# A change to a kernel

A Trainium2 kernel in Tile for eight cores. Each change is traced through the code before it is run; then its result is given, and at the end why.

## The inputs

From the reference program:

~~~python
D_MODEL = 1024
BATCH = 1
SEQ = 512
DEPTH = 1
D_FF = 2816
FOX_HEADS = 8
FOX_HEAD_DIM = 64
FOX_WIDTH = FOX_HEADS * FOX_HEAD_DIM
Q_BLOCK = 128
GLA_HEADS = 4
GLA_DK = 64
GLA_DV = 128
GLA_KEY_WIDTH = GLA_HEADS * GLA_DK
GLA_VAL_WIDTH = GLA_HEADS * GLA_DV
GLA_GATE_RANK = 16
GLA_TAU = 16.0
GLA_CHUNK = 64
NORM_EPS = 1e-6
IN_SPLITS = [FOX_WIDTH, FOX_WIDTH, FOX_WIDTH, FOX_HEADS,
             GLA_KEY_WIDTH, GLA_KEY_WIDTH, GLA_VAL_WIDTH, GLA_GATE_RANK, GLA_VAL_WIDTH,
             D_MODEL, D_MODEL]
D_IN = sum(IN_SPLITS)
IN_OFFSETS = [sum(IN_SPLITS[:i + 1]) for i in range(len(IN_SPLITS) - 1)]
kernel_name = "hybrid_fox_gla_gated_macaron"
_drawn_inputs = setup_float32
def setup_float32(seed: int = 0) -> dict:
    key = jax.random.key(0)
    ks = jax.random.split(key, 24)
    L = DEPTH
    def w(k, shape, fan_in):
        return jax.random.normal(k, shape, jnp.float32) * fan_in ** -0.5
    def gain(k, n):
        return 1.0 + 0.05 * jax.random.normal(k, (L, n), jnp.float32)
    return {
        "x": jax.random.normal(ks[0], (BATCH, SEQ, D_MODEL), jnp.float32),
        "ffn1_pre_g": gain(ks[1], D_MODEL),
        "ffn1_w_gate": w(ks[2], (L, D_MODEL, D_FF), D_MODEL),
        "ffn1_w_up": w(ks[3], (L, D_MODEL, D_FF), D_MODEL),
        "ffn1_w_down": w(ks[4], (L, D_FF, D_MODEL), D_FF),
        "ffn1_post_g": gain(ks[5], D_MODEL),
        "mix_pre_g": gain(ks[6], D_MODEL),
        "w_in": w(ks[7], (L, D_MODEL, D_IN), D_MODEL),
        "b_forget": 0.1 * jax.random.normal(ks[8], (L, FOX_HEADS), jnp.float32),
        "w_alpha_up": w(ks[9], (L, GLA_GATE_RANK, GLA_KEY_WIDTH), GLA_GATE_RANK),
        "b_alpha": 0.1 * jax.random.normal(ks[10], (L, GLA_KEY_WIDTH), jnp.float32),
        "gla_norm_g": gain(ks[11], GLA_VAL_WIDTH),
        "w_branch_fox": w(ks[12], (L, FOX_WIDTH, D_MODEL), FOX_WIDTH),
        "w_branch_gla": w(ks[13], (L, GLA_VAL_WIDTH, D_MODEL), GLA_VAL_WIDTH),
        "w_out": w(ks[14], (L, D_MODEL, D_MODEL), D_MODEL),
        "mix_post_g": gain(ks[15], D_MODEL),
        "ffn2_pre_g": gain(ks[16], D_MODEL),
        "ffn2_w_gate": w(ks[17], (L, D_MODEL, D_FF), D_MODEL),
        "ffn2_w_up": w(ks[18], (L, D_MODEL, D_FF), D_MODEL),
        "ffn2_w_down": w(ks[19], (L, D_FF, D_MODEL), D_FF),
        "ffn2_post_g": gain(ks[20], D_MODEL),
    }
def setup_float32(seed=0):
    import zlib
    import numpy as np
    out = dict(_drawn_inputs(seed))
    spreads = {}
    factors = {'ffn2_post_g': 3.743}
    for name, (base, spread) in spreads.items():
        noise = np.random.default_rng([zlib.crc32(name.encode()), seed]).standard_normal(out[name].shape)
        drawn = base * np.exp(spread * noise) if base else spread * noise
        out[name] = __import__('jax').numpy.asarray(drawn.astype(out[name].dtype))
    for name, factor in factors.items():
        out[name] = (out[name] * factor).astype(out[name].dtype)
    return out
def setup_inputs():
    return {k: jnp.asarray(v).astype(jnp.bfloat16) for k, v in setup_float32(0).items()}
~~~

## The kernel

This version passes the check below. Parts that the changes do not touch are left out, as marked.

~~~python
from concourse import mybir
import concourse.bass as bass
AF = mybir.ActivationFunctionType
OP = mybir.AluOpType
AX = mybir.AxisListType
BF = mybir.dt.bfloat16
F32 = mybir.dt.float32
CORES = ("core_a", "core_b", "hbm")
EPS = 1e-6
class Tap:
    def __init__(self, eng):
        self.eng, self.last = eng, None
    def __getattr__(self, name):
        def call(*args, **kw):
            self.last = getattr(self.eng, name)(*args, **kw)
            return self.last
        return call
def input_shard_spec():
    return {
        "ffn1_w_gate": (None, None, CORES),
        "ffn1_w_up": (None, None, CORES),
        "ffn1_w_down": (None, CORES, None),
        "ffn2_w_gate": (None, None, CORES),
        "ffn2_w_up": (None, None, CORES),
        "ffn2_w_down": (None, CORES, None),
        "w_branch_fox": (None, None, CORES),
        "w_branch_gla": (None, None, CORES),
    }
ORDER = """
a02 a00 a02 a00 a00 a02 a02 a01 a00 a00 a02 a00 a01 a01 a02 a01 a01 a11 a01 A0 A0 A0 A0 A0 a11 A0 A0 A0 A0 A0 A0 Lv k A0 A0 A0 A0 A0 A0 A0 A0 A0 a10
Lg A0 d a10 six a12 a11 Lo a10 t0 a12 a11 t0 a10 Lv a11 a10 a10 a10 a12 Lv a11 a11 a12 a10 a12 a12 t0 a11 a12 a12 t0 t0 A1 A1 t0 A1 t0 t0 A1 A1 A1 A1
A1 A1 t0 A1 A1 t0 A1 t0 A1 A1 A1 A1 A1 A1 A1 t0 A1 t0 t0 A1 t1 d t0 t1 t1 Lf t1 t0 t1 t1 t1 Lo P0 t1 P0 t1 t1 P0 P0 P0 t1 P0 t1 P0 P0 t1 t1 P0 P0 Lg
P0 t1 P0 v0 P0 t1 v0 r0 P0 Lf v0 v0 Lb G0 G0 G0 c0 G0 r0 y0 Lo c0 r0 y0 x0 P1 x0 G0 G0 G0 P1 Lb y0 G0 G0 x0 P1 P1 x0 P1 r1 G0 P1 P1 y0 G0 x0 G0 G0 P1
y0 G0 y0 G0 r0 P1 P1 y0 g0 G0 P1 G0 P1 G0 G0 G0 x0 x0 P1 g0 G0 c1 G0 P1 G0 G1 G0 F0 g0 v1 G0 G1 G0 F0 v1 G1 v1 x1 G1 c1 o0 G1 v1 y1 G1 G1 Lo x1 g0 r1
G1 g1 G1 G1 y1 G1 g0 g0 G1 G1 R0 y1 G1 G1 R0 G1 g1 R0 x1 R0 G1 y1 R0 r1 G1 y1 Lf G1 x1 G1 y1 G1 r1 G1 y1 G1 G1 x1 G1 u0 x1 g1 u0 x1 u0 u0 F1 d d u0 u0
G1 u0 F1 o1 u0 g1 u0 u0 g1 u0 u0 d d u0 g1 d w0 d u0 R1 R1 w0 d R1 d d u0 R1 b00 R1 b00 u1 u1 b01 u1 u1 b02 b01 b00 b00 b00 b01 u1 Lf u1 u1 b02 b00
b01 u1 b02 b01 b00 b01 b02 b02 b01 b00 u1 u1 u1 b01 b02 B0 B0 b02 B0 b02 u1 u1 u1 B0 B0 B0 B0 B0 B0 B0 B0 u1 B0 B0 B0 w1 B0 B0 B0 B0 B0 B0 w1 b10 b11
f0 w0 b10 b12 f0 b11 b11 b10 f0 b10 B0 f0 b11 b10 b11 f0 f0 b10 b11 f0 b12 f0 b11 f0 f0 b12 b10 b12 b12 b12 b10 b11 f0 B1 B1 b12 B1 f0 f0 b12 B1 B1 B1
B1 B1 f0 B1 B1 B1 B1 B1 B1 B1 B1 B1 B1 B1 B1 f1 w1 B1 d d f1 s0 f1 f1 f1 f1 f1 s0 f1 f1 f1 f1 f1 f1 f1 f1 s1 s1
"""
def kernel(tc, ins, outs):
    nc = tc.nc
    out = outs[0]
    RG = [list(range(8))]
    PE, ACT, DVE, POOL, SP = nc.tensor, nc.scalar, Tap(nc.vector), nc.gpsimd, nc.sync
    pid = nc.sync.partition_id()
    pida = nc.scalar.partition_id()
    H = 2
    SIX = "natural_log_exp_and_others"
    with (
        tc.sbuf_pool(name="const", bufs=1) as cp,
        tc.sbuf_pool(name="xch", bufs=1) as xp,
        tc.sbuf_pool(name="work", bufs=2) as wp,
        tc.psum_pool(name="psum", bufs=1) as pp,
        tc.manual_schedule(),
    ):
        def mm_psum(name):
            return pp.tile([128, 512], F32, name=name, tag="mm", bufs=4)
        def at_psum(name, dt=F32):
            return pp.tile([128, 512 if dt == F32 else 1024], dt, name=name, tag="at", bufs=2)
        def sm_psum(name, dt=F32):
            return pp.tile([128, 512 if dt == F32 else 1024], dt, name=name, tag="sm", bufs=2)
        def after(dma, ins):
            tc.add_manual_dep(dma.ins, ins.ins.name, mybir.DependencyInfo(mybir.DependencyClass.Sync, mybir.DependencyReason.DATA), reason="load order")
        def xb(name, n=256):
            return [xp.tile([128, 8, n], BF, name=f"{name}{h}") for h in range(H)]
        xg, ug, og, vg, fg, yr = xb("xg"), xb("ug"), xb("og"), xb("vg"), xb("fg"), xb("yr", 32)
        r1 = [xb(f"r1{i}", 128) for i in range(2)]
        r2 = [xb(f"r2{i}", 128) for i in range(2)]
        rg = xp.tile([128, 8, 32], F32, name="rg")
        shared = [rg] + xg + ug + og + vg + fg + yr + r1[0] + r1[1] + r2[0] + r2[1]
        xs = cp.tile([64, 1024], BF, name="xs")
        for h, (eng, c) in enumerate(((SP, pid), (ACT, pida))):
            eng.dma_start(out=xs[h * 32:(h + 1) * 32, :], in_=ins["x"][0, bass.ds(c * 32 + h * 256, 32), :])
        def ffn_tiles(n):
            return (cp.tile([128, 8, 352], BF, name=f"wg{n}"), cp.tile([128, 8, 352], BF, name=f"wu{n}"), cp.tile([128, 3, 1024], BF, name=f"wd{n}"))
        ffn1 = ffn2 = ffn_tiles(1)
        def load_d(n, w):
            return [SP.dma_start(out=w[2][:, 0:2, :], in_=ins[f"ffn{n}_w_down"][0, 0:256, :].rearrange("(j p) d -> p j d", p=128)),
                    SP.dma_start(out=w[2][0:96, 2, :], in_=ins[f"ffn{n}_w_down"][0, 256:352, :])]
        gain0 = cp.tile([8, 128], BF, name="gain0")
        POOL.dma_start(out=gain0[:], in_=ins["ffn1_pre_g"][0].rearrange("(k p) -> k p", p=128))
        SP.dma_start(out=ffn1[0][:], in_=ins["ffn1_w_gate"][0].rearrange("(k p) f -> p k f", p=128))
        ACT.preload_act_table_set(SIX)
        GN = ["ffn1_post_g", "mix_pre_g", "mix_post_g", "ffn2_pre_g", "ffn2_post_g"]
        gains = cp.tile([40, 128], BF, name="gains")
        zb = cp.tile([128, 1], BF, name="zb")
        gn = cp.tile([64, 1], BF, name="gn")
        wa = cp.tile([128, 64], BF, name="wa")
        hp = (pid // 2) * 64
        ident = cp.tile([128, 128], BF, name="ident")
        ones = cp.tile([128, 128], BF, name="ones")
        zeros = cp.tile([128, 256], BF, name="zeros")
        cmask = cp.tile([128, 128], BF, name="cmask")
        warm = cp.tile([128, 512], BF, name="warm")
        gmask = cp.tile([128, 64], F32, name="gmask")
        rmask = cp.tile([128, 256], F32, name="rmask")
        eps = cp.tile([128, 1], F32, name="eps")
        wz = cp.tile([128, 128], F32, name="wz")
        onesf = cp.tile([64, 128], F32, name="onesf")
        w1 = cp.tile([128, 8, 640], BF, name="w1")
        wv = cp.tile([128, 8, 192], BF, name="wv")
        POOL.memset(zeros[:], 0.0)
        POOL.memset(ones[:], 1.0)
        POOL.memset(ident[:], 0.0)
        POOL.affine_select(out=ident[:], in_=ident[:], compare_op=OP.not_equal, fill=1.0, base=0, pattern=[[-1, 128]], channel_multiplier=1)
        POOL.memset(eps[:], EPS)
        POOL.memset(warm[:], 0.25)
        POOL.memset(onesf[:], 1.0)
        G = cp.tile([128, 6, 8], F32, name="G")
        def gain(i):
            return G[:, i, :].unsqueeze(2).to_broadcast([128, 8, 32])
        def kt(ap):
            return ap.rearrange("p (k j) -> p k j", k=8)
        def late_consts():
# ... lines 116 to 132 left out
        kT = cp.tile([128, 512], BF, name="kT")
        vS = cp.tile([128, 4, 192], BF, name="vS")
        cb = cp.tile([128, 512], F32, name="cb")
        Sf = [cp.tile([128, 128], F32, name=f"Sf{i}") for i in range(9)]
        Sb = [cp.tile([128, 128], BF, name=f"Sb{i}") for i in range(9)]
        qis = [cp.tile([128, 256], BF, name=f"qi{i}") for i in range(H)]
        ats = [cp.tile([128, 2, 128], BF, name=f"at{i}") for i in range(H)]
        cinit = cp.tile([128, 1], F32, name="cinit")
        zbf = cp.tile([128, 1], F32, name="zbf")
        gnf = cp.tile([64, 1], F32, name="gnf")
        h0 = [cp.tile([128, 256], F32, name=f"h0_{h}") for h in range(H)]
        h1 = [cp.tile([128, 256], F32, name=f"h1_{h}") for h in range(H)]
        h2 = [cp.tile([128, 256], F32, name=f"h2_{h}") for h in range(H)]
        h2t = [cp.tile([128, 256], F32, name=f"h2t_{h}") for h in range(H)]
        with tc.collective(replica_groups=RG, shared_outs=[t[:] for t in shared], sems=22) as cc:
            sems = iter(cc.sems)
            marks = {}
            def gather(dst, src):
                s = next(sems)
                inc = cc.remote_dma_broadcast_einops(dst, src, remote_sem=s, repeat="R p f -> S p R f")
                cc.wait_inc(s, inc, acquire=[dst])
            def a2a(dst, src):
                s = next(sems)
                inc = cc.remote_dma_broadcast_einops(dst, src, remote_sem=s, rearrange="R p S f -> S p R f")
                cc.wait_inc(s, inc, acquire=[dst])
            def spin(n):
                ps = mm_psum("spin")
                for _ in range(n):
                    PE.matmul(ps[:], ident[:], warm[:], start=True, stop=True)
            ss = wp.tile([64, 1], F32, name="ss", tag="ss")
            junk = wp.tile([64, 1024], BF, name="junk", tag="junk", bufs=1)
            ACT.activation(junk[:], xs[:], AF.Square, accum_out=ss[:])
            pgt = sm_psum("pgt", BF)
            PE.transpose(pgt[:, 0:8], gain0[:], ident[0:8, 0:8])
            px = at_psum("px", BF)
            for k in range(8):
                PE.transpose(px[:, k * 64:(k + 1) * 64], xs[:, k * 128:(k + 1) * 128], ident[0:64, 0:64])
            pxv = px[:, 0:512].rearrange("p (k j) -> p k j", k=8)
            DVE.tensor_copy(G[:, 0, :], pgt[:, 0:8])
            ux = [wp.tile([128, 256], BF, name=f"ux{h}", tag="u") for h in range(H)]
            marks["x0"] = DVE.tensor_tensor(kt(ux[0][:]), pxv[:, :, 0:32], gain(0), OP.mult)
            gather(xg[0][:], ux[0][:])
            rx = wp.tile([64, 1], F32, name="rx", tag="rx")
            ACT.activation(rx[:], ss[:], AF.Ln, scale=1.0 / 1024, bias=eps[0:64])
            marks["rx"] = ACT.activation(rx[:], rx[:], AF.Exp, scale=-0.5)
            after(SP.dma_start(out=ffn1[1][:], in_=ins["ffn1_w_up"][0].rearrange("(k p) f -> p k f", p=128)), marks["rx"])
            for i, n in enumerate(GN):
                SP.dma_start(out=gains[i * 8:(i + 1) * 8, :], in_=ins[n][0].rearrange("(k p) -> k p", p=128))
            small = [
                (zb[0:64, :], ins["b_forget"][0, bass.ds(pid, 1)].unsqueeze(0).to_broadcast([64, 1])),
                (zb[64:128, :], ins["b_alpha"][0, bass.ds(hp, 64)].unsqueeze(1)),
                (gn[:], ins["gla_norm_g"][0, bass.ds(pid * 64, 64)].unsqueeze(1)),
                (wa[96:112, :], ins["w_alpha_up"][0, :, bass.ds(hp, 64)]),
            ]
            for d, i in small:
                SP.dma_start(out=d, in_=i)
            hx = wp.tile([128, 256], F32, name="hx", tag="hg")
            dx = wp.tile([64, 64], F32, name="dx", tag="dx")
            DVE.tensor_scalar(dx[:], ident[0:64, 0:64], rx[:], None, OP.mult)
            spin(4)
            prx = sm_psum("prx")
            PE.matmul(prx[:, 0:64], onesf[:], dx[:], start=True, stop=True)
            spin(2)
            rsx = wp.tile([128, 32], F32, name="rsx", tag="rsx", bufs=1)
            DVE.tensor_copy(rsx[:], prx[:, 0:32])
            gather(rg[:], rsx[:])
            DVE.tensor_tensor(kt(hx[:]), pxv[:, :, 32:64], gain(0), OP.mult)
            marks["x1"] = DVE.tensor_tensor(kt(ux[1][:]), kt(hx[:]), prx[:, 32:64].unsqueeze(1).to_broadcast([128, 8, 32]), OP.mult)
            gather(xg[1][:], ux[1][:])
            ACT.preload_act_table_set("silu_and_others")
            for h in range(H):
                DVE.tensor_copy(kt(h0[h][:]), pxv[:, :, h * 32:(h + 1) * 32])
            late_consts()
            def small_consts():
                pg2 = sm_psum("pg2", BF)
                PE.transpose(pg2[:, 0:40], gains[:], ident[0:40, 0:40])
                DVE.tensor_copy(G[:, 1:6, :].rearrange("p i k -> p (i k)"), pg2[:, 0:40])
                DVE.tensor_scalar(G[:, 1, :], G[:, 1, :], 0.5, None, OP.mult)
                DVE.tensor_scalar(G[:, 5, :], G[:, 5, :], 0.5, None, OP.mult)
                DVE.tensor_copy(wz[96:112, 64:128], wa[96:112, :])
                DVE.tensor_copy(zbf[:], zb[:])
                DVE.tensor_copy(gnf[:], gn[:])
                yield
            for d in load_d(1, ffn1):
                after(d, marks["x1"])
            win = ins["w_in"][0].rearrange("(k p) f -> p k f", p=128)
            def load_w(lst, mark):
                for dst, col, n in lst:
                    d = SP.dma_start(out=dst, in_=win[:, :, 2568:2584] if col is None else win[:, :, bass.ds(col, n)])
                    if mark is not None:
                        after(d, mark)
            load_w((
                (w1[:, :, 256:320], pid * 64 + 2584, 64),
                (w1[:, :, 320:321], pid + 1536, 1),
                (w1[:, :, 352:368], None, 16),
                (w1[:, :, 0:64], pid * 64, 64),
                (w1[:, :, 64:128], hp + 1544, 64),
                (w1[:, :, 128:192], pid * 64 + 512, 64),
                (w1[:, :, 192:256], hp + 1800, 64),
            ), None)
            def mm8(ps, w, c0, m, g, off=0):
                for k in range(8):
                    PE.matmul(ps[0:m, off:off + 256].rearrange("p (r j) -> p r j", r=8), w[:, k, c0:c0 + m],
                              g[:, :, k * 32:(k + 1) * 32], start=k == 0, stop=k == 7)
            hTs = {}
            def ffn_chunk(g, w, h, nm, j, native):
                m = 128 if j < 2 else 96
                if (nm, h) not in hTs:
                    hTs[nm, h] = wp.tile([128, 3, 256], BF, name=f"hT{nm}{h}", tag="hT")
                hT = hTs[nm, h]
                pg = mm_psum(f"g{nm}{h}{j}")
                mm8(pg, w[0], j * 128, m, g)
                yield
                s = wp.tile([128, 256], F32, name=f"s{nm}{h}{j}", tag="silu_s", bufs=3)
                rv = rg[:].rearrange("p r j -> p (r j)")
                if native:
                    DVE.tensor_tensor(s[0:m], pg[0:m, 0:256], rv[0:m], OP.mult)
                else:
                    t = wp.tile([128, 256], F32, name=f"t{nm}{h}{j}", tag="silu_t", bufs=3)
                    DVE.tensor_scalar(t[0:m], pg[0:m, 0:256], -44.0, None, OP.max)
                yield
                pu = mm_psum(f"u{nm}{h}{j}")
                mm8(pu, w[1], j * 128, m, g)
                yield
                if native:
                    ACT.activation(s[0:m], s[0:m], AF.Silu)
                    yield
                    DVE.tensor_tensor(s[0:m], s[0:m], rv[0:m], OP.mult)
                    yield
                else:
                    for i, kw in enumerate((dict(scale=-1.0), dict(bias=1.0), dict(scale=-1.0))):
                        ACT.activation(s[0:m], (s if i else t)[0:m], AF.Ln if i == 1 else AF.Exp, **kw)
                        yield
                    DVE.tensor_tensor(s[0:m], t[0:m], s[0:m], OP.mult)
                    yield
                DVE.tensor_tensor(hT[0:m, j, :], s[0:m], pu[0:m, 0:256], OP.mult)
                yield
            def ffn_down(w, h, dst, nm):
                wd, hT = w[2], hTs[nm, h]
                src = [wp.tile([128, 8, 128], BF, name=f"src{nm}{h}{i}", tag=f"rs_src{i}") for i in range(2)]
                pd = {}
                def part(k, js):
                    if k not in pd:
                        pd[k] = mm_psum(f"d{nm}{h}{k}")
                    for j in js:
                        m = 128 if j < 2 else 96
                        PE.matmul(pd[k][:, 0:256], wd[0:m, j, k * 128:(k + 1) * 128], hT[0:m, j, :], start=j == 0, stop=j == 2)
                for k in range(3):
                    part(k, (0, 1))
                    yield
                for k in range(8):
                    part(k, (2,) if k < 3 else (0, 1, 2))
                    yield
                    ov = src[k // 4][:, :, (k % 4) * 32:(k % 4 + 1) * 32]
                    iv = pd[k][:, 0:256].rearrange("p (s j) -> p s j", s=8)
                    marks[f"{nm}{h}{k}"] = ACT.activation(ov, iv, AF.Copy) if k % 2 == 0 else DVE.tensor_copy(ov, iv)
                    yield
                    if k % 4 == 3:
                        a2a(dst[k // 4][h][:], src[k // 4][:])
                        yield
            def fold(r, h, nm):
                if h == 0:
                    f = wp.tile([128, 256], F32, name=f"fold{nm}{h}", tag="fold", bufs=1)
# ... lines 296 to 304 left out
            def ssq(src, nm):
                sq = wp.tile([128, 256], BF, name=f"sq_{nm}", tag="sq", bufs=3)
                ACT.activation(sq[:], src, AF.Square)
                return sq
            def msum(sq, nm):
# ... lines 310 to 313 left out
                rs = wp.tile([128, 32], F32, name=f"rs_{nm}", tag="rs")
# ... lines 315 to 319 left out
            def norms(ps, h_old, gpost, h_new, gpre, nm, dst):
                sq = ssq(ps, f"{nm}p")
                yield
                hg = wp.tile([128, 256], F32, name=f"pg_{nm}", tag="hg")
                DVE.tensor_tensor(kt(hg[:]), kt(ps), gain(gpost), OP.mult)
                yield
                rs = yield from msum(sq, f"{nm}p")
                DVE.tensor_tensor(kt(hg[:]), kt(hg[:]), rs, OP.mult)
                yield
                DVE.tensor_tensor(h_new, hg[:], h_old, OP.add)
                yield
                sq = ssq(h_new, f"{nm}q")
                yield
                hg = wp.tile([128, 256], F32, name=f"hg_{nm}", tag="hg")
                DVE.tensor_tensor(kt(hg[:]), kt(h_new), gain(gpre), OP.mult)
                yield
                rs = yield from msum(sq, f"{nm}q")
                u = wp.tile([128, 256], BF, name=f"u_{nm}", tag="u")
                marks[f"u{nm}"] = DVE.tensor_tensor(kt(u[:]), kt(hg[:]), rs, OP.mult)
                yield
                gather(dst, u[:])
                yield
            def tok1(h):
                for ps in fold(r1, h, "a"):
                    yield
                yield from norms(ps[:, 0:256], h0[h][:], 1, h1[h][:], 2, f"a{h}", ug[h][:])
            def tok2(h):
                pm = sm_psum(f"pm{h}")
                for k in range(8):
                    for R in range(8):
                        PE.matmul(pm[:, k * 32:(k + 1) * 32], wo[:, R, k * 128:(k + 1) * 128], yr[h][:, R, :], start=R == 0, stop=R == 7)
                yield
                yield from norms(pm[:, 0:256], h1[h][:], 3, h2[h][:], 4, f"b{h}", vg[h][:])
            def sigmoid(t, p, n, nm, M, key):
                s = M[key] = wp.tile([128, n], BF, name=f"sg_s{nm}", tag=f"sg_s{n}")
                for i, kw in enumerate((dict(scale=-1.0), dict(bias=1.0), dict(scale=-1.0))):
                    d = s if i == 2 else wp.tile([128, n], F32, name=f"sg_e{nm}", tag=f"sg_e{n}", bufs=1) if i == 0 else d
                    ACT.activation(d[0:p], t[0:p] if i == 0 else e[0:p], AF.Ln if i == 1 else AF.Exp, **kw)
                    e = d
                    yield
            mix = [{} for _ in range(H)]
            def proj(h):
# ... lines 362 to 365 left out
                fa = wp.tile([128, 256], F32, name=f"fa{h}", tag="fa", bufs=1)
                ACT.activation(fa[64:112], p3[64:112, 0:256], AF.Copy)
                yield
                xr = M["xr"] = wp.tile([64, 256], F32, name=f"xr{h}", tag="xr")
# ... lines 370 to 374 left out
                qT = M["qT"] = wp.tile([128, 256], BF, name=f"qT{h}", tag="qT")
# ... lines 376 to 383 left out
                z = wp.tile([128, 256], F32, name=f"z{h}", tag="z", bufs=1)
                la = wp.tile([128, 256], F32, name=f"la{h}", tag="la", bufs=1)
# ... lines 386 to 395 left out
                bc = M["bc"] = wp.tile([128, 256], F32, name=f"bc{h}", tag="bc")
# ... lines 397 to 401 left out
            def fox_bias(h):
                bc = mix[h]["bc"]
                POOL.tensor_scalar(cb[0:64, h * 256:(h + 1) * 256], bc[0:64, :], -8.0, None, OP.mult)
                yield
                ACT.activation(cb[64:128, h * 256:(h + 1) * 256], bc[0:64, :], AF.Copy, scale=-8.0)
                yield
            def vals(h):
                g = ug[h]
                for t2 in range(2):
                    t = h * 2 + t2
                    pv = mm_psum(f"pv{t}")
                    for k in range(8):
                        for q in range(4):
                            PE.matmul(pv[q * 32:(q + 1) * 32, 0:192], g[:, t2 * 4 + q, k * 32:(k + 1) * 32], wv[:, k, :], start=k == 0, stop=k == 7)
                    yield
                    if t2 == 0:
                        ACT.activation(vS[:, t, :], pv[:, 0:192], AF.Copy)
                    else:
                        DVE.tensor_copy(vS[:, t, :], pv[:, 0:192])
                    yield
            def silu_r(h):
                M = mix[h]
                yield from sigmoid(M["xr"], 64, 256, f"r{h}", M, "sr")
                gr = M["gr"] = wp.tile([64, 256], F32, name=f"gr{h}", tag="gr")
                DVE.tensor_tensor(gr[:], M["xr"][:], M["sr"][0:64, :], OP.mult)
                yield
            def gates(h):
                pg = mm_psum(f"pg{h}")
                mm8(pg, w1, 384, 128, ug[h], 0)
                yield
                mm8(pg, w1, 512, 128, ug[h], 256)
                yield
                t = wp.tile([128, 512], F32, name=f"gt{h}", tag="gt", bufs=1)
                DVE.tensor_scalar(t[:], pg[:], -44.0, None, OP.max)
                yield
                yield from sigmoid(t, 128, 512, f"g{h}", mix[h], "sg")
            def gla(h):
                M = mix[h]
                bc, qT = M["bc"], M["qT"]
                eb = M["eb"] = wp.tile([128, 256], F32, name=f"eb{h}", tag="eb")
                enb = wp.tile([128, 256], F32, name=f"enb{h}", tag="enb", bufs=1)
# ... lines 443 to 447 left out
                ki = wp.tile([128, 256], BF, name=f"ki{h}", tag="ki")
# ... lines 449 to 452 left out
                kst = wp.tile([128, 2, 64], BF, name=f"kst{h}", tag="kst")
# ... lines 454 to 494 left out
                sqo = wp.tile([128, 256], BF, name=f"sqo{h}", tag="sqo")
                ACT.activation(sqo[:], po[:, 0:256], AF.Square)
                yield
                og_ = wp.tile([64, 256], F32, name=f"og_{h}", tag="og_", bufs=1)
# ... lines 499 to 503 left out
                rso = wp.tile([64, 256], F32, name=f"rso{h}", tag="rso", bufs=1)
# ... lines 505 to 510 left out
            osrc = [cp.tile([128, 256], BF, name=f"osrc{h}") for h in range(H)]
            pTs = {}
            def fox(h, t2):
                M = mix[h]
                t = h * 2 + t2
                ke = (t + 1) * 128
                ps = at_psum(f"s{t}")
                PE.matmul(ps[:, 0:ke], M["qT"][0:64, t2 * 128:(t2 + 1) * 128], kT[0:64, 0:ke], start=True, stop=False)
                PE.matmul(ps[:, t * 128:ke], ident[:], cmask[:], start=False, stop=True)
                yield
                sc = wp.tile([128, 512], F32, name=f"sc{t}", tag="sc", bufs=3)
                nm = wp.tile([128, 1], F32, name=f"nm{t}", tag="nm")
                DVE.tensor_tensor_reduce(sc[:, 0:ke], ps[:, 0:ke], cb[:, 0:ke], -0.125, 3e38, OP.add, OP.min, nm[:])
                yield
                p = wp.tile([128, 512], BF, name=f"p{t}", tag="p", bufs=3)
                sm = wp.tile([128, 1], F32, name=f"sm{t}", tag="smx")
                ACT.activation(p[:, 0:ke], sc[:, 0:ke], AF.Exp, scale=-1.0, bias=nm[:], accum_out=sm[:])
                yield
                rc = wp.tile([128, 1], F32, name=f"rc{t}", tag="rc")
                DVE.reciprocal(rc[:], sm[:])
                yield
                dg = wp.tile([128, 128], BF, name=f"dg{t}", tag="dg", bufs=3)
                DVE.tensor_scalar(dg[:], ident[:], rc[:], None, OP.mult)
                yield
                pT = at_psum(f"pT{t}")
                for b in range(t + 1):
                    PE.matmul(pT[:, b * 128:(b + 1) * 128], p[:, b * 128:(b + 1) * 128], dg[:], start=True, stop=True)
                yield
                o = pTs[t] = wp.tile([128, 512], BF, name=f"pTs{t}", tag="pTs", bufs=3)
                if t2 == 0:
                    ACT.activation(o[:, 0:ke], pT[:, 0:ke], AF.Copy)
                else:
                    DVE.tensor_copy(o[:, 0:ke], pT[:, 0:ke])
                yield
            def fox_out(h):
                pof = sm_psum(f"pof{h}")
                for t2 in range(2):
                    t = h * 2 + t2
                    for b in range(t + 1):
                        PE.matmul(pof[64:128, t2 * 128:(t2 + 1) * 128], vS[:, b, 0:64], pTs[t][:, b * 128:(b + 1) * 128], start=b == 0, stop=b == t)
                yield
                ACT.activation(osrc[h][64:128, :], pof[64:128, 0:256], AF.Copy)
                yield
            def send_o(h):
                gather(og[h][:], osrc[h][:])
                yield
            def branch(h):
                M = mix[h]
# ... lines 559 to 564 left out
                yf = wp.tile([128, 256], F32, name=f"yf{h}", tag="yf", bufs=1)
                yg = wp.tile([128, 256], F32, name=f"yg{h}", tag="yg", bufs=1)
                ys = wp.tile([128, 8, 32], BF, name=f"ys{h}", tag="ys")
# ... lines 568 to 575 left out
            def rows(h):
                hb = wp.tile([128, 256], BF, name=f"hb{h}", tag="hb", bufs=1)
# ... lines 578 to 591 left out
            def fin(h):
                sq = wp.tile([128, 256], BF, name=f"sq_c{h}", tag="sq", bufs=3)
                hg = wp.tile([128, 256], BF, name=f"fh{h}", tag="fh")
# ... lines 595 to 610 left out
                rs = wp.tile([128, 1], F32, name=f"frs{h}", tag="frs")
# ... lines 612 to 615 left out
                fs = wp.tile([128, 256], BF, name=f"fs{h}", tag="fs")
# ... lines 617 to 630 left out
            wb = cp.tile([128, 8, 128], BF, name="wb")
            wo = cp.tile([128, 8, 1024], BF, name="wo")
            def held(dst, src):
                after(SP.dma_start(out=dst, in_=src), DVE.last)
            def load_v():
                for c, col in ((0, pid * 64 + 1024), (64, pid * 64 + 2056), (128, (pid // 2) * 128 + (1 - pid % 2) * 64 + 2056)):
                    held(wv[:, :, c:c + 64], win[:, :, bass.ds(col, 64)])
                    yield
            def load_g():
                for c, col in ((384, pid * 128 + 3096), (512, pid * 128 + 4120)):
                    held(w1[:, :, c:c + 128], win[:, :, bass.ds(col, 128)])
                    yield
            def load_b():
                for r, n in ((0, "gla"), (64, "fox")):
                    held(wb[r:r + 64], ins[f"w_branch_{n}"][0].rearrange("(r p) c -> p r c", p=64))
                    yield
            def load_o():
                wov = ins["w_out"][0].rearrange("(r p) d -> p r d", p=128)
                for i in range(4):
                    held(wo[:, i * 2:i * 2 + 2, :], wov[:, i * 2:i * 2 + 2, :])
                    yield
            def load_f():
                for i, nm in ((0, "gate"), (1, "up")):
                    held(ffn2[i][:], ins[f"ffn2_w_{nm}"][0].rearrange("(k p) f -> p k f", p=128))
                    yield
                held(ffn2[2][:, 0:2, :], ins["ffn2_w_down"][0, 0:256, :].rearrange("(j p) d -> p j d", p=128))
                yield
                held(ffn2[2][0:96, 2, :], ins["ffn2_w_down"][0, 256:352, :])
                yield
            def six():
                ACT.preload_act_table_set(SIX)
                yield
            def spins():
                while True:
                    spin(1)
                    yield
            T = {"six": six(), "k": small_consts(), "Lv": load_v(), "Lg": load_g(), "Lb": load_b(), "Lo": load_o(), "Lf": load_f()}
            for h in range(H):
                for j in range(3):
                    T[f"a{h}{j}"] = ffn_chunk(xg[h], ffn1, h, "a", j, h == 0)
                    T[f"b{h}{j}"] = ffn_chunk(vg[h], ffn2, h, "b", j, False)
                for n, g in dict(A=ffn_down(ffn1, h, r1, "a"), B=ffn_down(ffn2, h, r2, "b"), t=tok1(h), u=tok2(h), P=proj(h), c=fox_bias(h), v=vals(h),
                                 r=silu_r(h), g=gates(h), G=gla(h), x=fox(h, 0), y=fox(h, 1), F=fox_out(h), o=send_o(h), R=branch(h), w=rows(h),
                                 f=fin(h), s=store(h)).items():
# ... lines 675 to 681 left out
~~~

## The check

Each version is built for the chip and then run in the instruction-level simulator with its race detector on. The run must end, and the outputs must be finite and agree with the reference within bounds. A version can fail by a data race, a semaphore race, a deadlock, NaN or inf, wrong values, a read of memory that it has not written, or a refusal by the build. The simulator fills memory that was never written with NaN and refuses most reads of bytes that still belong to an earlier tile. Tile gives a tile its slot at its first write; tiles of one tag take their slots in the order in which the code first writes them, while other ready work may be reordered; a deadlock over slots is found when the kernel is built.

## Change 1, to the kernel above

~~~diff
--- before.py
+++ after.py
@@ -27,24 +27,23 @@
         "w_branch_gla": (None, None, CORES),
     }
 ORDER = """
-a02 a00 a02 a00 a00 a02 a02 a01 a00 a00 a02 a00 a01 a01 a02 a01 a01 a11 a01 A0 A0 A0 A0 A0 a11 A0 A0 A0 A0 A0 A0 Lv k A0 A0 A0 A0 A0 A0 A0 A0 A0 a10
-Lg A0 d a10 six a12 a11 Lo a10 t0 a12 a11 t0 a10 Lv a11 a10 a10 a10 a12 Lv a11 a11 a12 a10 a12 a12 t0 a11 a12 a12 t0 t0 A1 A1 t0 A1 t0 t0 A1 A1 A1 A1
-A1 A1 t0 A1 A1 t0 A1 t0 A1 A1 A1 A1 A1 A1 A1 t0 A1 t0 t0 A1 t1 d t0 t1 t1 Lf t1 t0 t1 t1 t1 Lo P0 t1 P0 t1 t1 P0 P0 P0 t1 P0 t1 P0 P0 t1 t1 P0 P0 Lg
-P0 t1 P0 v0 P0 t1 v0 r0 P0 Lf v0 v0 Lb G0 G0 G0 c0 G0 r0 y0 Lo c0 r0 y0 x0 P1 x0 G0 G0 G0 P1 Lb y0 G0 G0 x0 P1 P1 x0 P1 r1 G0 P1 P1 y0 G0 x0 G0 G0 P1
-y0 G0 y0 G0 r0 P1 P1 y0 g0 G0 P1 G0 P1 G0 G0 G0 x0 x0 P1 g0 G0 c1 G0 P1 G0 G1 G0 F0 g0 v1 G0 G1 G0 F0 v1 G1 v1 x1 G1 c1 o0 G1 v1 y1 G1 G1 Lo x1 g0 r1
-G1 g1 G1 G1 y1 G1 g0 g0 G1 G1 R0 y1 G1 G1 R0 G1 g1 R0 x1 R0 G1 y1 R0 r1 G1 y1 Lf G1 x1 G1 y1 G1 r1 G1 y1 G1 G1 x1 G1 u0 x1 g1 u0 x1 u0 u0 F1 d d u0 u0
-G1 u0 F1 o1 u0 g1 u0 u0 g1 u0 u0 d d u0 g1 d w0 d u0 R1 R1 w0 d R1 d d u0 R1 b00 R1 b00 u1 u1 b01 u1 u1 b02 b01 b00 b00 b00 b01 u1 Lf u1 u1 b02 b00
-b01 u1 b02 b01 b00 b01 b02 b02 b01 b00 u1 u1 u1 b01 b02 B0 B0 b02 B0 b02 u1 u1 u1 B0 B0 B0 B0 B0 B0 B0 B0 u1 B0 B0 B0 w1 B0 B0 B0 B0 B0 B0 w1 b10 b11
-f0 w0 b10 b12 f0 b11 b11 b10 f0 b10 B0 f0 b11 b10 b11 f0 f0 b10 b11 f0 b12 f0 b11 f0 f0 b12 b10 b12 b12 b12 b10 b11 f0 B1 B1 b12 B1 f0 f0 b12 B1 B1 B1
-B1 B1 f0 B1 B1 B1 B1 B1 B1 B1 B1 B1 B1 B1 B1 f1 w1 B1 d d f1 s0 f1 f1 f1 f1 f1 s0 f1 f1 f1 f1 f1 f1 f1 f1 s1 s1
+a00 q q La q a01 X q a02 q X X X La si X X X X X X Lw Lw Lw Lw Lw Lw Lw a02 a00 a00 a02 a02 a00 a00 a02 a00 a01 a01 a02 a01 a01 a11 a01 A0 A0 A0 A0 A0
+a11 A0 A0 A0 A0 A0 A0 Lv k A0 A0 A0 A0 A0 A0 A0 A0 A0 a10 Lg A0 d a10 six a12 a11 Lo a10 t0 a12 a11 t0 a10 Lv a11 a10 a10 a10 a12 Lv a11 a11 a12 a10
+a12 a12 t0 a11 a12 a12 t0 t0 A1 A1 t0 A1 t0 t0 A1 A1 A1 A1 A1 A1 t0 A1 A1 t0 A1 t0 A1 A1 A1 A1 A1 A1 A1 t0 A1 t0 t0 A1 t1 d t0 t1 t1 Lf t1 t0 t0 t0 t1
+t1 t1 Lo P0 t1 P0 t1 t1 P0 P0 P0 t1 P0 t1 P0 P0 t1 t1 P0 P0 Lg P0 t1 P0 v0 P0 t1 v0 r0 P0 Lf v0 v0 Lb G0 G0 G0 c0 G0 r0 y0 Lo c0 r0 y0 x0 P1 x0 G0 G0
+G0 P1 Lb y0 G0 G0 x0 P1 P1 x0 P1 r1 G0 P1 P1 y0 G0 x0 G0 G0 P1 y0 G0 y0 G0 r0 P1 P1 y0 g0 G0 P1 G0 P1 G0 G0 G0 x0 x0 P1 g0 G0 c1 G0 P1 G0 G1 G0 F0 g0
+v1 G0 G1 G0 F0 v1 G1 v1 x1 G1 c1 o0 G1 v1 y1 G1 G1 Lo x1 g0 r1 G1 g1 G1 G1 y1 G1 g0 g0 G1 G1 R0 y1 G1 G1 R0 G1 g1 R0 x1 R0 G1 y1 R0 r1 G1 y1 Lf G1 x1
+G1 y1 G1 r1 G1 y1 G1 G1 x1 G1 u0 x1 g1 u0 x1 u0 u0 F1 d d u0 u0 G1 u0 F1 o1 u0 g1 u0 u0 g1 u0 u0 d d u0 g1 d w0 d u0 R1 R1 w0 d R1 d d u0 u0 u0 R1 b00
+R1 b00 u1 u1 b01 u1 u1 b02 b01 b00 b00 b00 b01 u1 Lf u1 u1 b02 b00 b01 u1 b02 b01 b00 b01 b02 b02 b01 b00 u1 u1 u1 b01 b02 B0 B0 b02 B0 b02 u1 u1 u1
+B0 B0 B0 B0 B0 B0 B0 B0 u1 B0 B0 B0 w1 B0 B0 B0 B0 B0 B0 w1 b10 b11 f0 w0 b10 b12 f0 b11 b11 b10 f0 b10 B0 f0 b11 b10 b11 f0 f0 b10 b11 f0 b12 f0 b11
+f0 f0 b12 b10 b12 b12 b12 b10 b11 f0 B1 B1 b12 B1 f0 f0 b12 B1 B1 B1 B1 B1 f0 B1 B1 B1 B1 B1 B1 B1 B1 B1 B1 B1 B1 f1 w1 B1 d d f1 s0 f1 f1 f1 f1 f1 s0
+f1 f1 f1 f1 f1 f1 f1 f1 s1 s1
 """
 def kernel(tc, ins, outs):
     nc = tc.nc
     out = outs[0]
     RG = [list(range(8))]
     PE, ACT, DVE, POOL, SP = nc.tensor, nc.scalar, Tap(nc.vector), nc.gpsimd, nc.sync
-    pid = nc.sync.partition_id()
-    pida = nc.scalar.partition_id()
     H = 2
     SIX = "natural_log_exp_and_others"
     with (
@@ -64,30 +63,39 @@
             tc.add_manual_dep(dma.ins, ins.ins.name, mybir.DependencyInfo(mybir.DependencyClass.Sync, mybir.DependencyReason.DATA), reason="load order")
         def xb(name, n=256):
             return [xp.tile([128, 8, n], BF, name=f"{name}{h}") for h in range(H)]
-        xg, ug, og, vg, fg, yr = xb("xg"), xb("ug"), xb("og"), xb("vg"), xb("fg"), xb("yr", 32)
+        og, fg, yr = xb("og"), xb("fg"), xb("yr", 32)
+        xg1 = xp.tile([128, 8, 256], BF, name="xg1")
+        ug, vg = ([[xp.tile([128, 8, 128], BF, name=f"{n}0{i}") for i in range(2)], xp.tile([128, 8, 256], BF, name=f"{n}1")] for n in ("ug", "vg"))
         r1 = [xb(f"r1{i}", 128) for i in range(2)]
         r2 = [xb(f"r2{i}", 128) for i in range(2)]
-        rg = xp.tile([128, 8, 32], F32, name="rg")
-        shared = [rg] + xg + ug + og + vg + fg + yr + r1[0] + r1[1] + r2[0] + r2[1]
-        xs = cp.tile([64, 1024], BF, name="xs")
-        for h, (eng, c) in enumerate(((SP, pid), (ACT, pida))):
-            eng.dma_start(out=xs[h * 32:(h + 1) * 32, :], in_=ins["x"][0, bass.ds(c * 32 + h * 256, 32), :])
+        rg = cp.tile([128, 256], F32, name="rg")
+        xA = cp.tile([128, 8, 256], BF, name="xA")
+        shared = [xg1] + og + ug[0] + vg[0] + [ug[1], vg[1]] + fg + yr + r1[0] + r1[1] + r2[0] + r2[1]
         def ffn_tiles(n):
             return (cp.tile([128, 8, 352], BF, name=f"wg{n}"), cp.tile([128, 8, 352], BF, name=f"wu{n}"), cp.tile([128, 3, 1024], BF, name=f"wd{n}"))
         ffn1 = ffn2 = ffn_tiles(1)
         def load_d(n, w):
             return [SP.dma_start(out=w[2][:, 0:2, :], in_=ins[f"ffn{n}_w_down"][0, 0:256, :].rearrange("(j p) d -> p j d", p=128)),
                     SP.dma_start(out=w[2][0:96, 2, :], in_=ins[f"ffn{n}_w_down"][0, 256:352, :])]
+        xa = [cp.tile([128, 1024], BF, name=f"xa{i}") for i in range(2)]
+        xs = cp.tile([64, 1024], BF, name="xs")
         gain0 = cp.tile([8, 128], BF, name="gain0")
-        POOL.dma_start(out=gain0[:], in_=ins["ffn1_pre_g"][0].rearrange("(k p) -> k p", p=128))
-        SP.dma_start(out=ffn1[0][:], in_=ins["ffn1_w_gate"][0].rearrange("(k p) f -> p k f", p=128))
+        ACT.dma_start(out=gain0[:], in_=ins["ffn1_pre_g"][0].rearrange("(k p) -> k p", p=128))
+        for i in range(2):
+            SP.dma_start(out=xa[i][:], in_=ins["x"][0, i * 128:(i + 1) * 128, :])
+        for i in range(2):
+            SP.dma_start(out=ffn1[0][:, i * 4:i * 4 + 4, :], in_=ins["ffn1_w_gate"][0, i * 512:(i + 1) * 512, :].rearrange("(k p) f -> p k f", p=128))
+        pida = nc.scalar.partition_id()
+        for i, h in enumerate((1, 0)):
+            ACT.dma_start(out=xs[i * 32:(i + 1) * 32, :], in_=ins["x"][0, bass.ds(pida * 32 + h * 256, 32), :])
+        SP.dma_start(out=ffn1[1][:], in_=ins["ffn1_w_up"][0].rearrange("(k p) f -> p k f", p=128))
+        pid = nc.sync.partition_id()
         ACT.preload_act_table_set(SIX)
         GN = ["ffn1_post_g", "mix_pre_g", "mix_post_g", "ffn2_pre_g", "ffn2_post_g"]
         gains = cp.tile([40, 128], BF, name="gains")
         zb = cp.tile([128, 1], BF, name="zb")
         gn = cp.tile([64, 1], BF, name="gn")
         wa = cp.tile([128, 64], BF, name="wa")
-        hp = (pid // 2) * 64
         ident = cp.tile([128, 128], BF, name="ident")
         ones = cp.tile([128, 128], BF, name="ones")
         zeros = cp.tile([128, 256], BF, name="zeros")
@@ -97,16 +105,16 @@
         rmask = cp.tile([128, 256], F32, name="rmask")
         eps = cp.tile([128, 1], F32, name="eps")
         wz = cp.tile([128, 128], F32, name="wz")
-        onesf = cp.tile([64, 128], F32, name="onesf")
+        onesf = cp.tile([128, 128], F32, name="onesf")
         w1 = cp.tile([128, 8, 640], BF, name="w1")
         wv = cp.tile([128, 8, 192], BF, name="wv")
-        POOL.memset(zeros[:], 0.0)
-        POOL.memset(ones[:], 1.0)
+        POOL.memset(warm[:], 0.25)
         POOL.memset(ident[:], 0.0)
         POOL.affine_select(out=ident[:], in_=ident[:], compare_op=OP.not_equal, fill=1.0, base=0, pattern=[[-1, 128]], channel_multiplier=1)
         POOL.memset(eps[:], EPS)
-        POOL.memset(warm[:], 0.25)
         POOL.memset(onesf[:], 1.0)
+        POOL.memset(ones[:], 1.0)
+        POOL.memset(zeros[:], 0.0)
         G = cp.tile([128, 6, 8], F32, name="G")
         def gain(i):
             return G[:, i, :].unsqueeze(2).to_broadcast([128, 8, 32])
@@ -159,25 +167,23 @@
                 ps = mm_psum("spin")
                 for _ in range(n):
                     PE.matmul(ps[:], ident[:], warm[:], start=True, stop=True)
-            ss = wp.tile([64, 1], F32, name="ss", tag="ss")
-            junk = wp.tile([64, 1024], BF, name="junk", tag="junk", bufs=1)
-            ACT.activation(junk[:], xs[:], AF.Square, accum_out=ss[:])
+            spin(4)
             pgt = sm_psum("pgt", BF)
             PE.transpose(pgt[:, 0:8], gain0[:], ident[0:8, 0:8])
-            px = at_psum("px", BF)
+            DVE.tensor_copy(G[:, 0, :], pgt[:, 0:8])
+            pxa = [at_psum(f"pxa{i}", BF) for i in range(2)]
+            for i in range(2):
+                for k in range(8):
+                    PE.transpose(pxa[i][:, k * 128:(k + 1) * 128], xa[i][:, k * 128:(k + 1) * 128], ident[:])
+            spin(2)
             for k in range(8):
-                PE.transpose(px[:, k * 64:(k + 1) * 64], xs[:, k * 128:(k + 1) * 128], ident[0:64, 0:64])
-            pxv = px[:, 0:512].rearrange("p (k j) -> p k j", k=8)
-            DVE.tensor_copy(G[:, 0, :], pgt[:, 0:8])
-            ux = [wp.tile([128, 256], BF, name=f"ux{h}", tag="u") for h in range(H)]
-            marks["x0"] = DVE.tensor_tensor(kt(ux[0][:]), pxv[:, :, 0:32], gain(0), OP.mult)
-            gather(xg[0][:], ux[0][:])
-            rx = wp.tile([64, 1], F32, name="rx", tag="rx")
-            ACT.activation(rx[:], ss[:], AF.Ln, scale=1.0 / 1024, bias=eps[0:64])
-            marks["rx"] = ACT.activation(rx[:], rx[:], AF.Exp, scale=-0.5)
-            after(SP.dma_start(out=ffn1[1][:], in_=ins["ffn1_w_up"][0].rearrange("(k p) f -> p k f", p=128)), marks["rx"])
+                ACT.activation(xA[:, k, 0:128], pxa[0][:, k * 128:(k + 1) * 128], AF.Copy, scale=G[:, 0, k:k + 1])
+            for i in range(4):
+                DVE.tensor_tensor(xA[:, i * 2:i * 2 + 2, 128:256], pxa[1][:, i * 256:(i + 1) * 256].rearrange("p (k j) -> p k j", k=2),
+                                  G[:, 0, i * 2:i * 2 + 2].unsqueeze(2).to_broadcast([128, 2, 128]), OP.mult)
             for i, n in enumerate(GN):
                 SP.dma_start(out=gains[i * 8:(i + 1) * 8, :], in_=ins[n][0].rearrange("(k p) -> k p", p=128))
+            hp = (pid // 2) * 64
             small = [
                 (zb[0:64, :], ins["b_forget"][0, bass.ds(pid, 1)].unsqueeze(0).to_broadcast([64, 1])),
                 (zb[64:128, :], ins["b_alpha"][0, bass.ds(hp, 64)].unsqueeze(1)),
@@ -186,23 +192,59 @@
             ]
             for d, i in small:
                 SP.dma_start(out=d, in_=i)
-            hx = wp.tile([128, 256], F32, name="hx", tag="hg")
-            dx = wp.tile([64, 64], F32, name="dx", tag="dx")
-            DVE.tensor_scalar(dx[:], ident[0:64, 0:64], rx[:], None, OP.mult)
-            spin(4)
-            prx = sm_psum("prx")
-            PE.matmul(prx[:, 0:64], onesf[:], dx[:], start=True, stop=True)
-            spin(2)
-            rsx = wp.tile([128, 32], F32, name="rsx", tag="rsx", bufs=1)
-            DVE.tensor_copy(rsx[:], prx[:, 0:32])
-            gather(rg[:], rsx[:])
-            DVE.tensor_tensor(kt(hx[:]), pxv[:, :, 32:64], gain(0), OP.mult)
-            marks["x1"] = DVE.tensor_tensor(kt(ux[1][:]), kt(hx[:]), prx[:, 32:64].unsqueeze(1).to_broadcast([128, 8, 32]), OP.mult)
-            gather(xg[1][:], ux[1][:])
-            ACT.preload_act_table_set("silu_and_others")
-            for h in range(H):
-                DVE.tensor_copy(kt(h0[h][:]), pxv[:, :, h * 32:(h + 1) * 32])
             late_consts()
+            def rms_a():
+                ss = wp.tile([128, 2], F32, name="ssa", tag="ssa", bufs=1)
+                junk = wp.tile([128, 1024], BF, name="junk", tag="junk")
+                ACT.activation(junk[:], xa[0][:], AF.Square, accum_out=ss[:, 0:1])
+                junk = wp.tile([128, 1024], BF, name="junk", tag="junk")
+                DVE.tensor_tensor_reduce(junk[:], xa[1][:], xa[1][:], 1.0, 0.0, OP.mult, OP.add, ss[:, 1:2])
+                yield
+                ACT.activation(ss[:], ss[:], AF.Ln, scale=1.0 / 1024, bias=eps[:])
+                ACT.activation(ss[:], ss[:], AF.Exp, scale=-0.5)
+                yield
+                da = wp.tile([128, 256], F32, name="da", tag="hg")
+                for i in range(2):
+                    DVE.tensor_scalar(da[:, i * 128:(i + 1) * 128], ident[:], ss[:, i:i + 1], None, OP.mult)
+                yield
+                pr = sm_psum("pra")
+                PE.matmul(pr[:, 0:256], onesf[:], da[:], start=True, stop=True)
+                yield
+                DVE.tensor_copy(rg[:], pr[:, 0:256])
+                yield
+            def own_x():
+                px = sm_psum("px", BF)
+                for k in range(8):
+                    PE.transpose(px[:, k * 64:(k + 1) * 64], xs[:, k * 128:(k + 1) * 128], ident[0:64, 0:64])
+                yield
+                pxv = px[:, 0:512].rearrange("p (k j) -> p k j", k=8)
+                ss = wp.tile([32, 1], F32, name="ssb", tag="ssb", bufs=1)
+                junk = wp.tile([128, 1024], BF, name="junk", tag="junk")
+                DVE.tensor_tensor_reduce(junk[0:32], xs[0:32, :], xs[0:32, :], 1.0, 0.0, OP.mult, OP.add, ss[:])
+                yield
+                ACT.activation(ss[:], ss[:], AF.Ln, scale=1.0 / 1024, bias=eps[0:32])
+                ACT.activation(ss[:], ss[:], AF.Exp, scale=-0.5)
+                yield
+                dx = wp.tile([32, 32], F32, name="dx", tag="dx", bufs=1)
+                DVE.tensor_scalar(dx[:], ident[0:32, 0:32], ss[:], None, OP.mult)
+                yield
+                prx = sm_psum("prx")
+                PE.matmul(prx[:, 0:32], onesf[0:32], dx[:], start=True, stop=True)
+                yield
+                hx = wp.tile([128, 256], F32, name="hx", tag="hg")
+                DVE.tensor_tensor(kt(hx[:]), pxv[:, :, 0:32], gain(0), OP.mult)
+                yield
+                u = wp.tile([128, 256], BF, name="ux1", tag="u")
+                marks["x1"] = DVE.tensor_tensor(kt(u[:]), kt(hx[:]), prx[:, 0:32].unsqueeze(1).to_broadcast([128, 8, 32]), OP.mult)
+                yield
+                gather(xg1[:], u[:])
+                yield
+                for h in range(H):
+                    DVE.tensor_copy(kt(h0[h][:]), pxv[:, :, (1 - h) * 32:(2 - h) * 32])
+                    yield
+            def silu_set():
+                ACT.preload_act_table_set("silu_and_others")
+                yield
             def small_consts():
                 pg2 = sm_psum("pg2", BF)
                 PE.transpose(pg2[:, 0:40], gains[:], ident[0:40, 0:40])
@@ -213,27 +255,32 @@
                 DVE.tensor_copy(zbf[:], zb[:])
                 DVE.tensor_copy(gnf[:], gn[:])
                 yield
-            for d in load_d(1, ffn1):
-                after(d, marks["x1"])
+            def load_a():
+                held(ffn1[2][:, 0:2, :], ins["ffn1_w_down"][0, 0:256, :].rearrange("(j p) d -> p j d", p=128))
+                yield
+                held(ffn1[2][0:96, 2, :], ins["ffn1_w_down"][0, 256:352, :])
+                yield
             win = ins["w_in"][0].rearrange("(k p) f -> p k f", p=128)
-            def load_w(lst, mark):
-                for dst, col, n in lst:
-                    d = SP.dma_start(out=dst, in_=win[:, :, 2568:2584] if col is None else win[:, :, bass.ds(col, n)])
-                    if mark is not None:
-                        after(d, mark)
-            load_w((
-                (w1[:, :, 256:320], pid * 64 + 2584, 64),
-                (w1[:, :, 320:321], pid + 1536, 1),
-                (w1[:, :, 352:368], None, 16),
-                (w1[:, :, 0:64], pid * 64, 64),
-                (w1[:, :, 64:128], hp + 1544, 64),
-                (w1[:, :, 128:192], pid * 64 + 512, 64),
-                (w1[:, :, 192:256], hp + 1800, 64),
-            ), None)
+            def load_w():
+                for dst, col, n in (
+                    (w1[:, :, 256:320], pid * 64 + 2584, 64),
+                    (w1[:, :, 320:321], pid + 1536, 1),
+                    (w1[:, :, 352:368], None, 16),
+                    (w1[:, :, 0:64], pid * 64, 64),
+                    (w1[:, :, 64:128], hp + 1544, 64),
+                    (w1[:, :, 128:192], pid * 64 + 512, 64),
+                    (w1[:, :, 192:256], hp + 1800, 64),
+                ):
+                    held(dst, win[:, :, 2568:2584] if col is None else win[:, :, bass.ds(col, n)])
+                    yield
+            def kview(g, k):
+                if isinstance(g, list):
+                    return g[k // 4][:, :, (k % 4) * 32:(k % 4 + 1) * 32]
+                return g[:, :, k * 32:(k + 1) * 32]
             def mm8(ps, w, c0, m, g, off=0):
                 for k in range(8):
                     PE.matmul(ps[0:m, off:off + 256].rearrange("p (r j) -> p r j", r=8), w[:, k, c0:c0 + m],
-                              g[:, :, k * 32:(k + 1) * 32], start=k == 0, stop=k == 7)
+                              xA[:, k, :].rearrange("p (r j) -> p r j", r=8) if g is None else kview(g, k), start=k == 0, stop=k == 7)
             hTs = {}
             def ffn_chunk(g, w, h, nm, j, native):
                 m = 128 if j < 2 else 96
@@ -244,7 +291,7 @@
                 mm8(pg, w[0], j * 128, m, g)
                 yield
                 s = wp.tile([128, 256], F32, name=f"s{nm}{h}{j}", tag="silu_s", bufs=3)
-                rv = rg[:].rearrange("p r j -> p (r j)")
+                rv = rg[:]
                 if native:
                     DVE.tensor_tensor(s[0:m], pg[0:m, 0:256], rv[0:m], OP.mult)
                 else:
@@ -335,21 +382,29 @@
                 yield
                 rs = yield from msum(sq, f"{nm}q")
                 u = wp.tile([128, 256], BF, name=f"u_{nm}", tag="u")
-                marks[f"u{nm}"] = DVE.tensor_tensor(kt(u[:]), kt(hg[:]), rs, OP.mult)
-                yield
-                gather(dst, u[:])
+                if isinstance(dst, list):
+                    for i in range(2):
+                        ui = wp.tile([128, 128], BF, name=f"u_{nm}{i}", tag=f"uh{i}", bufs=1)
+                        DVE.tensor_tensor(ui[:].rearrange("p (k j) -> p k j", k=4), kt(hg[:])[:, i * 4:i * 4 + 4, :], rs[:, 0:4, :], OP.mult)
+                        yield
+                        gather(dst[i][:], ui[:])
+                        yield
+                    return
+                DVE.tensor_tensor(kt(u[:]), kt(hg[:]), rs, OP.mult)
+                yield
+                gather(dst[:], u[:])
                 yield
             def tok1(h):
                 for ps in fold(r1, h, "a"):
                     yield
-                yield from norms(ps[:, 0:256], h0[h][:], 1, h1[h][:], 2, f"a{h}", ug[h][:])
+                yield from norms(ps[:, 0:256], h0[h][:], 1, h1[h][:], 2, f"a{h}", ug[h])
             def tok2(h):
                 pm = sm_psum(f"pm{h}")
                 for k in range(8):
                     for R in range(8):
                         PE.matmul(pm[:, k * 32:(k + 1) * 32], wo[:, R, k * 128:(k + 1) * 128], yr[h][:, R, :], start=R == 0, stop=R == 7)
                 yield
-                yield from norms(pm[:, 0:256], h1[h][:], 3, h2[h][:], 4, f"b{h}", vg[h][:])
+                yield from norms(pm[:, 0:256], h1[h][:], 3, h2[h][:], 4, f"b{h}", vg[h])
             def sigmoid(t, p, n, nm, M, key):
                 s = M[key] = wp.tile([128, n], BF, name=f"sg_s{nm}", tag=f"sg_s{n}")
                 for i, kw in enumerate((dict(scale=-1.0), dict(bias=1.0), dict(scale=-1.0))):
@@ -412,7 +467,7 @@
                     pv = mm_psum(f"pv{t}")
                     for k in range(8):
                         for q in range(4):
-                            PE.matmul(pv[q * 32:(q + 1) * 32, 0:192], g[:, t2 * 4 + q, k * 32:(k + 1) * 32], wv[:, k, :], start=k == 0, stop=k == 7)
+                            PE.matmul(pv[q * 32:(q + 1) * 32, 0:192], kview(g, k)[:, t2 * 4 + q, :], wv[:, k, :], start=k == 0, stop=k == 7)
                     yield
                     if t2 == 0:
                         ACT.activation(vS[:, t, :], pv[:, 0:192], AF.Copy)
@@ -664,10 +719,10 @@
                 while True:
                     spin(1)
                     yield
-            T = {"six": six(), "k": small_consts(), "Lv": load_v(), "Lg": load_g(), "Lb": load_b(), "Lo": load_o(), "Lf": load_f()}
+            T = {"q": rms_a(), "X": own_x(), "si": silu_set(), "La": load_a(), "Lw": load_w(), "six": six(), "k": small_consts(), "Lv": load_v(), "Lg": load_g(), "Lb": load_b(), "Lo": load_o(), "Lf": load_f()}
             for h in range(H):
                 for j in range(3):
-                    T[f"a{h}{j}"] = ffn_chunk(xg[h], ffn1, h, "a", j, h == 0)
+                    T[f"a{h}{j}"] = ffn_chunk((None, xg1)[h], ffn1, h, "a", j, h == 0)
                     T[f"b{h}{j}"] = ffn_chunk(vg[h], ffn2, h, "b", j, False)
                 for n, g in dict(A=ffn_down(ffn1, h, r1, "a"), B=ffn_down(ffn2, h, r2, "b"), t=tok1(h), u=tok2(h), P=proj(h), c=fox_bias(h), v=vals(h),
                                  r=silu_r(h), g=gates(h), G=gla(h), x=fox(h, 0), y=fox(h, 1), F=fox_out(h), o=send_o(h), R=branch(h), w=rows(h),
~~~

### Trace

1. Hunks in order.
 - ORDER: new front (`a00 q q La q a01 X q a02 q X X X La si` and six more `X`, then seven `Lw`), plus two more `t0` and two more `u0`.
 - Exchange pool: `xg0` and `rg` leave it. `ug[0]` and `vg[0]` become two [128,8,128] tiles each.
 - Const pool: gains `rg` [128,256] F32, `xA` [128,8,256] BF and `xa` (two [128,1024] BF). `onesf` grows to 128 partitions.
 - Loads: the `xs` halves are swapped, `gain0` moves to ACT, gate weights come in two pieces, and memsets are reordered.
 - Body: x is transposed locally through `pxa` (tag at), followed by `rms_a`, `own_x` and `silu_set`. `junk` goes from one buffer to two.
 - `load_a` and `load_w` become `held` generators, and `kview` serves `mm8` and `vals`.
 - `norms`: split gathers through `uh0` and `uh1`.
 - T: new keys, and `None` for the h=0 input.

2. Are the generator steps matched by ORDER?
 - `rms_a` yields 5 times and there are 5 `q`. `own_x` yields 1 px, 2 square sum, 3 Ln/Exp, 4 dx, 5 prx, 6 hx, 7 u, 8 gather, 9 and 10 h0. The `X` tokens are 1+3+6 = 10.
 - `La` has 2, `Lw` 7, `si` 1. The native chunks keep six steps each.
 - `norms` with a list yields four times at the end instead of two, which the two added `t0` and the two added `u0` cover. The added `t0` precede `P0` and the added `u0` precede `b00`.
 Counts agree.

3. Do token indices agree? `xA` column i*128+n holds token i*128+n. Its view `(r j)` gives r*32+j, the token that rank r contributed to `xg0`. `rg[:, c]` comes from `da`, a diagonal of `ss[:, i]`, through all-ones `onesf`, so column c holds token c's scale. In `xs`, `enumerate((1, 0))` puts h=1 in rows 0:32. `own_x` sends 0:32 to `xg1`, and h0[0] reads `(1 - h) * 32` = 32:64, which is h=0. Values line up.

4. Halved gathers. `ui` for i=0 takes k=0..3 of `hg`, and `dst[0]` gets it with layout k*32+j. `kview(g, k)` for k=5 reads `g[1][:, :, 32:64]`, and k=7 reads 96:128. In `vals`, `kview(g, k)[:, t2 * 4 + q, :]` is [128,32], as before. `rs[:, 0:4, :]` needs a three-dimensional `rs`; `msum` is partly left out, but `kt(hg[:])` was multiplied by it whole, which fits [128,8,32] or its broadcast.

5. Semaphores: `sems=22`. The front used three (`xg0`, `rg`, `xg1`) and now uses one. `tok1(0)` and `tok2(0)` each use one more. The change is -2+2 = 0, so the iterator cannot run out sooner than it did.

6. PSUM slots. Tags hold 4+2+2 = 8 banks, each tile 2048 bytes. In sm, `pgt` is freed by the G copy, `px` takes a slot at X1, and `pra` takes the other at the fourth `q`. At X5 `prx` needs a slot while `px` still lives to X10, yet `pra` is freed by `DVE.tensor_copy(rg[:], pr[:, 0:256])` at the fifth `q`, before it. Slots come from a free pool, so no cycle arises. In mm three `pg` are open, the spins end with their last matmul, and a fourth slot serves the next `pu`.

7. Operand rules. BF transposes write BF PSUM in even, unit-step runs, which the Trainium skill's PSUM page allows. The DVE multiply of `pxa` has one PSUM input. `DVE.tensor_tensor_reduce(junk[0:32], xs[0:32, :], xs[0:32, :]` has two SBUF inputs in one quadrant. `onesf[0:32]` against `dx` is K=32 on both sides. `held` is defined further down, but the generators run afterwards, so the name exists by then.

8. SBUF bytes per partition: does the pool set still fit? Small tiles count as 32 bytes.
 - Exchange: og, fg, ug, vg, r1, r2 are 6*8192 = 49152; yr 1024; xg1 4096. Sum 54272.
 - Const, first part: rg 1024, xA 4096, wg+wu+wd 17408, xa 4096, xs 2048, gain0+gains 512, zb+gn 64, wa 128. Sum 29376.
 - Const, masks and so on: ident, ones, zeros, cmask 1280; warm 1024, gmask 256, rmask 1024, eps 32, wz 512, onesf 512; w1 10240, wv 3072, G 192. Running 47520.
 - Const, rest: kT, vS, cb 4608; Sf 4608, Sb 2304; qis+ats 2048; three scalars 96; eight h tiles 8192; osrc 1024; wb 2048; wo 16384. Sum 88832.

9. The work pool, with its buffers.
 - u 1024, junk 4096, ssa/ssb/dx 192, hg 2048, silu_s and silu_t 6144, hT 3072, rs_src0/1 8192, fold 1024, sq 1536, rs 256, uh0/1 512. Sum 28096.
 - The four sigmoid tags 1024+1024+2048+2048 = 6144. Running 34240.
 - fa 1024, xr 2048, qT 1024, z 1024, la 1024, bc 2048, gr 2048, gt 2048 = 12288. Running 46528.
 - eb 2048, enb 1024, ki 1024, kst 512, sqo 1024, og_ 1024, rso 1024 = 7680. Running 54208.
 - sc 6144, nm/smx/rc 192, p 3072, dg 768, pTs 3072 = 13248. Running 67456.
 - yf, yg, ys 3072; hb 512, fh 1024, frs 64, fs 1024. Sum 73152.

10. Total 54272+88832+73152 = 216256 bytes. The Trainium skill, in "SBUF — State Buffer", leaves about 208 KiB of trn2's 224 once the 16 KiB descriptor scratch is taken: 212992 bytes. The sum is 3264 over. Left-out lines could only add tiles.

11. Does the old version fit the same count? Exchange was 5120 larger, const 9216 smaller (`rg`, `xA`, `xa`), and work 1984 smaller (one junk buffer 2048, uh 512, front scalars the other way). Net growth is 6080, so the old sum was 210176, which is 2816 under the limit. The limit agrees with the passing code, and the change crosses it. Moving `gain0` off POOL does not shrink the reserved scratch by any printed line.

12. Remaining places. The new readers of `xA` and `rg` have local writers, tracked as ordinary tiles. `junk`'s third tile reuses the slot of one of the first two, which nothing reads. `u` in the list branch is never written, so it takes no slot at run time.

13. Weighing. Dataflow, step counts, semaphores and banks close. The one standing finding is space: two whole x tiles and a second junk buffer push the pools about 3 KiB past the usable partition. That would be met at allocation, before any run, on every schedule. The doubt lies in whether the usable size is exactly 208 KiB. The forecast is a refusal for lack of SBUF space.

Verdict before the run: the build refuses it (chance of passing: 34 in 100).

### Result

The version was refused by the build.

~~~text
ValueError: Not enough space for pool "work" with 71.4375 kb per partition, max_allocated=0 in MemoryType.SB. There was 68.09375 kb per partition left
Pool allocated at kernel.py:64
~~~

## Trying a fix

Step 10 of the trace found it. Its work sum of 73152 bytes is the message's 71.4375 kb; 68.09375 kb were left, 3424 bytes too few. A repair must free that: `junk`, 4096 bytes in its own tag, can share the equal-sized slots of `sc`, first written much later.

~~~diff
--- before.py
+++ after.py
@@ -196,7 +196,7 @@
             def rms_a():
                 ss = wp.tile([128, 2], F32, name="ssa", tag="ssa", bufs=1)
-                junk = wp.tile([128, 1024], BF, name="junk", tag="junk")
+                junk = wp.tile([128, 1024], BF, name="junk", tag="sc", bufs=3)
                 ACT.activation(junk[:], xa[0][:], AF.Square, accum_out=ss[:, 0:1])
-                junk = wp.tile([128, 1024], BF, name="junk", tag="junk")
+                junk = wp.tile([128, 1024], BF, name="junk", tag="sc", bufs=3)
                 DVE.tensor_tensor_reduce(junk[:], xa[1][:], xa[1][:], 1.0, 0.0, OP.mult, OP.add, ss[:, 1:2])
                 yield
@@ -220,5 +220,5 @@
                 pxv = px[:, 0:512].rearrange("p (k j) -> p k j", k=8)
                 ss = wp.tile([32, 1], F32, name="ssb", tag="ssb", bufs=1)
-                junk = wp.tile([128, 1024], BF, name="junk", tag="junk")
+                junk = wp.tile([128, 1024], BF, name="junk", tag="sc", bufs=3)
                 DVE.tensor_tensor_reduce(junk[0:32], xs[0:32, :], xs[0:32, :], 1.0, 0.0, OP.mult, OP.add, ss[:])
                 yield
~~~

The `junk` tag goes and `sc` keeps three slots of 2048 bytes, so work falls by 4 kb to 67.4375 kb, 0.65625 kb under what was left. The three `junk` tiles are never read and precede the first `x0` or `y0`, so no slot cycle arises. The refusal came before any later check, so a hidden fault in the new front or the halved gathers is the remaining risk. Chance of passing: 82 in 100.

The patched version passed the check.

The run confirms that 4096 bytes freed from the work pool are enough, 672 more than the shortage, and that `junk` and `sc` share slots without a deadlock or race. The patched version was not run on a chip. It cures the fault for the check and takes back no part of the change. The forecast's worry about a hidden fault in the new front or the halved gathers did not come true.

## Why change 1 failed

Each pool is reserved at full size when the kernel is built, as the message shows, whatever the lifetimes of its tiles. Without `offset=`, a tag costs its buffers times its largest tile, so tiles of one pool that are never alive together still add up under different tags. Before the change `junk` had `bufs=1`, and the const pool held no `xA`, `xa` or `rg`; that left room for every pool, although the exchange pool, which held `xg0` and `rg`, was 5120 bytes larger.

On a chip. The build refuses this version, so no program exists and nothing reaches a chip.

The trace in hindsight. The forecast was right. Steps 8 to 11 decided it. Step 10 is off in "3264 over": the shortfall is 3424, since 69728 bytes were left and not 69888. The missing 160 bytes lie outside the printed sums, in left-out lines or in the reserve; the message does not say which. The growth of 6080 in step 11 recounts correctly, but its old margin "2816 under" should be 2656 with those 160 bytes. The doubt in step 13 did not change the outcome. The token counts of step 2 and the PSUM slots of step 6 recount as written, and the patched version, which keeps both, passed.

To carry over. When a change adds or enlarges a tile, gives it a tag of its own or raises a tag's buffers, sum every pool tag in bytes as buffers times the largest tile, and compare with what the earlier pools leave.
